# A change to a kernel

A Trainium2 kernel in Tile. Each change is traced through the code before it is run; then its result is given, and at the end why.

## The inputs

From the reference program:

~~~python
D_MODEL = 1024
BATCH = 1
SEQ = 1024
DEPTH = 1
GRID_W = 64
CTX_LEN = 256
CONV_DIM = 512
CONV_WIDTH = 31
MLSTM_HEADS = 4
MLSTM_HEAD_DIM = 128
MLSTM_DIM = MLSTM_HEADS * MLSTM_HEAD_DIM
MIX_DIM = CONV_DIM + MLSTM_DIM
N_GATES = 2 * 2 * MLSTM_HEADS
Q_OFF = 2 * CONV_DIM
K_OFF = Q_OFF + MLSTM_DIM
V_OFF = K_OFF + MLSTM_DIM
O_OFF = V_OFF + MLSTM_DIM
G_OFF = O_OFF + MLSTM_DIM
IN_DIM = G_OFF + N_GATES
K_SCALE = MLSTM_HEAD_DIM ** -0.5
CHUNK = 64
D_FF = 2816
FFN_CONV_WIDTH = 3
N_MOD = 6
EPS = 1e-6
kernel_name = 'hybrid_conformer_mlstm_prefix_block'
_drawn_inputs = setup_inputs
def setup_inputs(seed: int = 0) -> dict:
    key = jax.random.key(seed)
    ks = jax.random.split(key, 20)
    def nrm(k, shape, std):
        return std * jax.random.normal(k, shape, jnp.float32)
    x = nrm(ks[0], (BATCH, SEQ, D_MODEL), 1.0)
    c = nrm(ks[1], (BATCH, D_MODEL), 1.0)
    ctx = nrm(ks[2], (BATCH, CTX_LEN, D_MODEL), 1.0)
    c_ctx = nrm(ks[3], (D_MODEL,), 1.0)
    w_ada = nrm(ks[4], (DEPTH, D_MODEL, N_MOD * D_MODEL), 0.5 * D_MODEL ** -0.5)
    b_ada = nrm(ks[5], (DEPTH, N_MOD * D_MODEL), 0.02)
    norm_g = 1.0 + nrm(ks[6], (DEPTH, 4, D_MODEL), 0.02)
    w_in = nrm(ks[7], (DEPTH, D_MODEL, IN_DIM), D_MODEL ** -0.5)
    f_bias = jnp.linspace(3.0, 6.0, MLSTM_HEADS, dtype=jnp.float32) + nrm(ks[8], (DEPTH, 2, 1, MLSTM_HEADS), 0.1)
    i_bias = nrm(ks[9], (DEPTH, 2, 1, MLSTM_HEADS), 0.1)
    b_gates = jnp.concatenate([i_bias, f_bias], axis=2).reshape(DEPTH, N_GATES)
    conv_w = nrm(ks[10], (DEPTH, CONV_WIDTH, CONV_DIM), CONV_WIDTH ** -0.5)
    conv_b = nrm(ks[11], (DEPTH, CONV_DIM), 0.02)
    conv_ln_g = 1.0 + nrm(ks[12], (DEPTH, CONV_DIM), 0.02)
    conv_ln_b = nrm(ks[13], (DEPTH, CONV_DIM), 0.02)
    mlstm_norm_g = 1.0 + nrm(ks[14], (DEPTH, MLSTM_DIM), 0.02)
    w_out = nrm(ks[15], (DEPTH, MIX_DIM, D_MODEL), MIX_DIM ** -0.5)
    w_up = nrm(ks[16], (DEPTH, D_MODEL, 2 * D_FF), D_MODEL ** -0.5)
    ffn_conv_w = nrm(ks[17], (DEPTH, FFN_CONV_WIDTH, D_FF), FFN_CONV_WIDTH ** -0.5)
    ffn_conv_b = nrm(ks[18], (DEPTH, D_FF), 0.02)
    w_down = nrm(ks[19], (DEPTH, D_FF, D_MODEL), D_FF ** -0.5)
    return {'x': x, 'c': c, 'ctx': ctx, 'c_ctx': c_ctx, 'w_ada': w_ada, 'b_ada': b_ada,
            'norm_g': norm_g, 'w_in': w_in, 'b_gates': b_gates, 'conv_w': conv_w,
            'conv_b': conv_b, 'conv_ln_g': conv_ln_g, 'conv_ln_b': conv_ln_b,
            'mlstm_norm_g': mlstm_norm_g, 'w_out': w_out, 'w_up': w_up,
            'ffn_conv_w': ffn_conv_w, 'ffn_conv_b': ffn_conv_b, 'w_down': w_down}
def setup_inputs(seed=0):
    import zlib
    import numpy as np
    out = dict(_drawn_inputs(seed))
    spreads = {}
    factors = {'norm_g': 3.256,
     'conv_b': 6.336,
     'conv_ln_g': 8.0,
     'conv_ln_b': 8.0,
     'mlstm_norm_g': 8.0,
     'ffn_conv_b': 8.0}
    for name, (base, spread) in spreads.items():
        noise = np.random.default_rng([zlib.crc32(name.encode()), seed]).standard_normal(out[name].shape)
        drawn = base * np.exp(spread * noise) if base else spread * noise
        out[name] = jnp.asarray(drawn.astype(out[name].dtype))
    for name, factor in factors.items():
        out[name] = (out[name] * factor).astype(out[name].dtype)
    return out
~~~

## The kernel

This version passes the check below.

~~~python
from contextlib import ExitStack, contextmanager
import concourse.bass as bass
import concourse.tile as tile
from concourse import mybir
from concourse.masks import make_identity
from concourse._compat import with_exitstack
F32 = mybir.dt.float32
F32R = mybir.dt.float32r
AF = mybir.ActivationFunctionType
ALU = mybir.AluOpType
P = 128
D = 1024
KT = D // P
NX = 1024
NC = 256
DFF = 2816
NFF = DFF // P
HD = 128
NH = 4
EPS = 1e-6
K_SCALE = HD ** -0.5
CW = 31
W = 64
NS = 308
@with_exitstack
def hybrid_block(ctx: ExitStack, tc: tile.TileContext, x, cx, cc, small, gb, w_ada,
                 wblk, wva, wvb, w_out, w_up, w_down, out):
    nc = tc.nc
    act, dve, pool, pe, sp = nc.scalar, nc.vector, nc.gpsimd, nc.tensor, nc.sync
    ctx.enter_context(tc.manual_schedule(engines={mybir.EngineType.SP}))
    const = ctx.enter_context(tc.tile_pool(name="const", bufs=1))
    s16 = ctx.enter_context(tc.tile_pool(name="s16", bufs=6))
    wp = ctx.enter_context(tc.tile_pool(name="wp", bufs=11))
    rawp = ctx.enter_context(tc.tile_pool(name="rawp", bufs=3))
    t4 = ctx.enter_context(tc.tile_pool(name="t4", bufs=10))
    sm = ctx.enter_context(tc.tile_pool(name="sm", bufs=2))
    mm = ctx.enter_context(tc.tile_pool(name="mm", bufs=4, space=bass.MemoryType.PSUM))
    tp = ctx.enter_context(tc.tile_pool(name="tp", bufs=4, space=bass.MemoryType.PSUM))
    dr = ctx.enter_context(tc.tile_pool(name="dr", bufs=1, space=bass.MemoryType.DRAM))
    def S16(dt=F32):
        return s16.tile([P, 4096], dt, tag="s16", name="s16")
    def WT(n=1024, dt=F32R):
        return wp.tile([P, n], dt, tag="w", name="w")
    def RAW(n=1024):
        return rawp.tile([P, n], F32, tag="raw", name="raw")
    def T4(dt=F32, n=1024):
        return t4.tile([P, n], dt, tag="t4", name="t4")
    def MM():
        return mm.tile([P, 512], F32, tag="mm", name="mm")
    def TP():
        return tp.tile([P, 512], F32, tag="tp", name="tp")
    def H2(n=512):
        return sm.tile([P, 512], F32, tag="h2", name="h2", bufs=8)[:, 0:n]
    def SM(n, tag, p=P, dt=F32, bufs=None):
        return sm.tile([p, n], dt, tag=tag, name=tag, bufs=bufs)
    @contextmanager
    def prio(off):
        save = tc.cur_priority
        tc.cur_priority = save + off
        yield
        tc.cur_priority = save
    ident = const.tile([P, P], F32, name="ident")
    make_identity(nc, ident)
    ones = const.tile([P, P], F32, name="ones")
    pool.memset(ones, 1.0)
    eps = const.tile([P, 1], F32, name="eps")
    pool.memset(eps, EPS)
    zero = const.tile([P, 1], F32, name="zero")
    pool.memset(zero, 0.0)
    mhalf = const.tile([P, 4], F32, name="mhalf")
    pool.memset(mhalf, -0.5)
    tri = []
    for d in range(2):
        m = const.tile([P, P], F32, name=f"tri{d}")
        pool.memset(m, 1.0)
        sgn = 1 if d == 0 else -1
        pool.affine_select(out=m, in_=m, pattern=[[sgn, P]], compare_op=ALU.is_ge, fill=0.0,
                           base=0, channel_multiplier=-sgn)
        tri.append(m)
    sml = const.tile([P, NS], F32, name="sml")
    sp.dma_start(sml, small)
    b_ada = sml[:, 0:48].rearrange("p (c k) -> p c k", k=KT)
    norm_g = sml[:, 48:80].rearrange("p (c k) -> p c k", k=KT)
    conv_b, ln_g, ln_b, hn_g = sml[:, 80:84], sml[:, 84:88], sml[:, 88:92], sml[:, 92:96]
    conv_w = sml[:, 96:220].rearrange("p (j t) -> p j t", t=CW)
    fw = sml[:, 220:286].rearrange("p (f t) -> p f t", t=3)
    fb = sml[:, 286:308]
    def split(raw, n=1024, eng=None):
        hi, lo = WT(n), WT(n)
        act.activation(out=hi, in_=raw, func=AF.Copy)
        (eng or pool).tensor_tensor(out=lo, in0=raw, in1=hi.bitcast(F32), op=ALU.subtract)
        return hi, lo
    def rsqrt_pow(out, v, n, tag, scale=1.0):
        w = SM(n, tag + "w")
        dve.tensor_scalar(out=w, in0=v, scalar1=scale, scalar2=EPS, op0=ALU.mult, op1=ALU.add)
        pool.tensor_tensor(out=out, in0=w, in1=mhalf[:, 0:n], op=ALU.pow)
    def run(g):
        for _ in g:
            pass
    def mm_block(o, w, hi, lo, ks=range(KT)):
        for k in ks:
            pe.matmul(o, w[0][:, k], hi[:, k], start=(k == 0), stop=False)
            pe.matmul(o, w[0][:, k], lo[:, k], start=False, stop=False)
            yield
        for k in ks:
            pe.matmul(o, w[1][:, k], hi[:, k], start=False, stop=(k == KT - 1))
            if k % 2:
                yield
    def load_raw(i):
        r = RAW()
        sp.dma_start(r, wblk[i])
        return r
    def split_blk(r, eng=None):
        hi, lo = split(r, eng=eng)
        return hi.rearrange("p (k n) -> p k n", k=8), lo.rearrange("p (k n) -> p k n", k=8)
    def load_blk(i):
        return split_blk(load_raw(i))
    xT = [S16().rearrange("p (k n) -> p k n", n=NX) for _ in range(2)]
    hT = []
    for hf in range(2):
        hi, lo = S16(F32R), S16(F32R)
        hT.append((hi.rearrange("p (k n) -> p k n", k=8), lo.rearrange("p (k n) -> p k n", k=8)))
    ss = SM(8, "ssx")
    rst = SM(8, "rstx")
    xt = {}
    AB = const.tile([P, 4, 8], F32, name="AB")
    mod = const.tile([P, 2, 6, 8], F32, name="mod")
    b1 = const.tile([P, 8], F32, name="b1")
    b4 = const.tile([P, 8], F32, name="b4")
    dve.tensor_scalar(out=b1, in0=b_ada[:, 1], scalar1=1.0, scalar2=None, op0=ALU.add)
    dve.tensor_scalar(out=b4, in0=b_ada[:, 4], scalar1=1.0, scalar2=None, op0=ALU.add)
    def x_load(hf):
        for t in range(4 * hf, 4 * hf + 4):
            xt[t] = T4()
            sp.dma_start(xt[t], x[t * P:(t + 1) * P, :])
    def x_norm(t):
        junk = hT[1][1][:, 2 * (t % 4):2 * (t % 4) + 2, :]
        act.activation(out=junk, in_=xt[t].rearrange("p (k n) -> p k n", k=2), func=AF.Square, accum_out=ss[:, t:t + 1])
        rsqrt_pow(rst[:, t:t + 1], ss[:, t:t + 1], 1, f"x{t % 2}", 1.0 / D)
        dve.tensor_scalar(out=xt[t], in0=xt[t], scalar1=rst[:, t:t + 1], scalar2=None, op0=ALU.mult)
    def x_transpose(hf):
        for k in range(KT):
            ps = TP()
            for t in range(4):
                pe.transpose(ps[:, t * P:(t + 1) * P], xt[4 * hf + t][:, k * P:(k + 1) * P], ident)
            dst = xT[k // 4][:, k % 4, hf * 512:(hf + 1) * 512]
            act.copy(out=dst, in_=ps)
    def silu_rows(dst, w, eng=None):
        sp.dma_start(dst[0:1, :], cc[w:w + 1, :])
        for hf in range(2):
            ps = TP()
            pe.matmul(ps, ones[0:1, :], dst[0:1, hf * 512:(hf + 1) * 512], start=True, stop=True)
            act.activation(out=dst[:, hf * 512:(hf + 1) * 512], in_=ps, func=AF.Silu)
    def mod_sum(r, s, w, ch, k):
        dve.scalar_tensor_tensor(out=r, in0=r, scalar=1.0, in1=s, op0=ALU.mult, op1=ALU.mult,
                                 accum_out=mod[:, w, ch, k:k + 1])
    def scale_shift(w, ch, A, B, g, ks=slice(0, KT)):
        one = b1 if ch == 0 else b4
        dve.tensor_tensor(out=A[:, ks], in0=mod[:, w, ch + 1, ks], in1=one[:, ks], op=ALU.add)
        dve.tensor_tensor(out=A[:, ks], in0=A[:, ks], in1=g[:, ks], op=ALU.mult)
        dve.tensor_tensor(out=B[:, ks], in0=mod[:, w, ch, ks], in1=b_ada[:, ch, ks], op=ALU.add)
    ada_raw = {}
    def mod_load(k):
        for ch in (1, 0):
            a = WT(1024, F32) if k < 3 else T4()
            sp.dma_start(a, w_ada[ch * KT + k])
            ada_raw[k, ch] = a
    def mod_k(k):
        for ch in (1, 0):
            mod_sum(ada_raw[k, ch], sx, 0, ch, k)
        scale_shift(0, 0, AB[:, 0], AB[:, 2], norm_g[:, 0], slice(k, k + 1))
    def mod_apply(k, hf):
        hi, lo = hT[hf]
        tmp = H2()
        src = xT[k // 4][:, k % 4, hf * 512:(hf + 1) * 512]
        if k >= 6 and hf:
            dve.tensor_scalar(out=tmp, in0=src, scalar1=AB[:, 0, k:k + 1], scalar2=AB[:, 2, k:k + 1], op0=ALU.mult,
                              op1=ALU.add)
            dve.tensor_copy(out=hi[:, k, :], in_=tmp)
        else:
            act.activation(out=tmp, in_=src, func=AF.Identity, scale=AB[:, 0, k:k + 1], bias=AB[:, 2, k:k + 1])
            act.activation(out=hi[:, k, :], in_=tmp, func=AF.Copy)
        (dve if k >= 6 and hf else pool).tensor_tensor(out=lo[:, k, :], in0=tmp, in1=hi[:, k, :].bitcast(F32),
                                                       op=ALU.subtract)
    u = {}
    def glu_evac(j, hf, pg, pa):
        sig = H2()
        act.activation(out=sig, in_=pg, func=AF.Sigmoid)
        dve.tensor_tensor(out=u[j][:, hf * 512:(hf + 1) * 512], in0=pa, in1=sig, op=ALU.mult)
    def conv(j):
        uv = u[j].rearrange("p (r c) -> p r c", c=W)
        act.activation(out=accf[:, j], in_=u[j], func=AF.Identity, scale=conv_w[:, j, 15:16],
                       bias=conv_b[:, j:j + 1])
        for t in range(CW):
            o = t - 15
            if o == 0:
                continue
            lo, hi = max(0, -o), min(W, W - o)
            dst = acc[:, j, :, lo:hi]
            dve.scalar_tensor_tensor(out=dst, in0=uv[:, :, lo + o:hi + o], scalar=conv_w[:, j, t:t + 1],
                                     in1=dst, op0=ALU.mult, op1=ALU.add)
    AB2 = const.tile([P, 2, 8], F32, name="AB2")
    Gt = {}
    def ada_stream(jobs):
        for w, ch, done in jobs:
            s = ada_rows(w)
            for k in range(KT):
                r = RAW()
                sp.dma_start(r, w_ada[ch * KT + k])
                mod_sum(r, s, w, ch, k)
                yield
            if done:
                done()
    rows = {}
    def ada_rows(w):
        if w not in rows:
            rows[w] = T4()
            silu_rows(rows[w], w)
        return rows[w]
    def gate_row(ch, g):
        gc = SM(8, "gcl", bufs=1)
        dve.tensor_tensor(out=gc, in0=mod[:, 0, ch], in1=b_ada[:, ch], op=ALU.add)
        dve.tensor_tensor(out=gc, in0=gc, in1=norm_g[:, g], op=ALU.mult)
        dg = RAW()
        for k in range(KT):
            act.mul(out=dg[:, k * P:(k + 1) * P], in_=ident, mul=gc[:, k:k + 1])
        G = SM(1024, "G", bufs=1)
        for hf in range(2):
            cs = slice(hf * 512, (hf + 1) * 512)
            ps = TP()
            pe.matmul(ps, ones, dg[:, cs], start=True, stop=True)
            act.copy(out=G[:, cs], in_=ps)
        Gt[ch] = G
    ada_g = ada_stream(((1, 1, None), (1, 0, lambda: scale_shift(1, 0, AB[:, 1], AB[:, 3], norm_g[:, 0])),
                        (0, 4, None), (0, 3, lambda: scale_shift(0, 3, AB2[:, 0], AB2[:, 1], norm_g[:, 2])),
                        (0, 2, None)))
    def ada_step(n):
        for _ in range(n):
            next(ada_g, None)
    def ctx_prepare():
        nonlocal hcT
        ct = [T4() for _ in range(2)]
        for t in range(2):
            sp.dma_start(ct[t], cx[t * P:(t + 1) * P, :])
        ssc = SM(2, "ssc")
        rsc = SM(2, "rsc")
        for t in range(2):
            junk = RAW()
            act.activation(out=junk, in_=ct[t], func=AF.Square, accum_out=ssc[:, t:t + 1])
        rsqrt_pow(rsc, ssc, 2, "c", 1.0 / D)
        for t in range(2):
            dve.tensor_scalar(out=ct[t], in0=ct[t], scalar1=rsc[:, t:t + 1], scalar2=None, op0=ALU.mult)
        hcT = S16(F32R).rearrange("p (w k n) -> p w k n", w=2, k=8)
        for k2 in range(4):
            ps = TP()
            for kk in range(2):
                for t in range(2):
                    pe.transpose(ps[:, kk * 256 + t * P:kk * 256 + (t + 1) * P],
                                 ct[t][:, (2 * k2 + kk) * P:(2 * k2 + kk + 1) * P], ident)
            tmp = H2()
            for kk in range(2):
                k = 2 * k2 + kk
                dve.tensor_scalar(out=tmp[:, kk * 256:(kk + 1) * 256], in0=ps[:, kk * 256:(kk + 1) * 256],
                                  scalar1=AB[:, 1, k:k + 1], scalar2=AB[:, 3, k:k + 1], op0=ALU.mult, op1=ALU.add)
            hi, lo = hcT[:, 0, 2 * k2:2 * k2 + 2, :], hcT[:, 1, 2 * k2:2 * k2 + 2, :]
            tv = tmp.rearrange("p (k n) -> p k n", k=2)
            act.activation(out=hi, in_=tv, func=AF.Copy)
            dve.tensor_tensor(out=lo, in0=tv, in1=hi.bitcast(F32), op=ALU.subtract)
    hcT = None
    acc = accf = None
    def load_pair(j):
        raws = load_raw(2 * j), load_raw(2 * j + 1)
        return split_blk(raws[0]), split_blk(raws[1])
    def v_split(pas):
        n = 256 + 16 * pas
        wv = wvb if pas else wva
        pieces = []
        for (k0, k1) in ((0, 3), (3, 6), (6, 8)) if pas else ((0, 4), (4, 8)):
            r = RAW()
            c = (k1 - k0) * n
            sp.dma_start(r[:, 0:c], wv[:, k0 * n:k1 * n])
            hi, lo = WT(), WT()
            act.activation(out=hi[:, 0:c], in_=r[:, 0:c], func=AF.Copy)
            pool.tensor_tensor(out=lo[:, 0:c], in0=r[:, 0:c], in1=hi[:, 0:c].bitcast(F32), op=ALU.subtract)
            for k in range(k0, k1):
                s = slice((k - k0) * n, (k - k0 + 1) * n)
                pieces.append((hi[:, s], lo[:, s]))
        return pieces
    def glu0(j, k):
        for hf in range(2):
            hi, lo = hT[hf]
            for q in range(2):
                run(mm_block(ps0[j, hf][q], wg[j][q], hi, lo, (k,)))
    ET = mybir.EngineType
    wg = {}
    ps0 = {}
    with tc.manual_schedule(engines={ET.SP, ET.Pool, ET.PE, ET.DVE, ET.Activation}):
        sx = SM(1024, "G", bufs=1)
        rows[0] = sx
        silu_rows(sx, 0)
        x_load(0)
        mod_load(0)
        raws = load_raw(0), load_raw(1)
        x_load(1)
        mod_load(1)
        mod_load(2)
        for t in range(4):
            x_norm(t)
        x_transpose(0)
        mod_k(0)
        wg[0] = split_blk(raws[0], dve), split_blk(raws[1], dve)
        mod_apply(0, 0)
        for t in range(4, 8):
            x_norm(t)
        x_transpose(1)
        raws = load_raw(2), load_raw(3)
        for k in range(3, KT):
            mod_load(k)
        mod_apply(0, 1)
        for hf in range(2):
            ps0[0, hf] = MM(), MM()
        glu0(0, 0)
        for hf in range(2):
            ps0[1, hf] = TP(), TP()
        late = {3: (0, 1), 4: (2, 3), 5: (4,), 6: (5, 6), 7: (7,)}
        for k in range(1, KT):
            mod_k(k)
            mod_apply(k, 0)
            mod_apply(k, 1)
            glu0(0, k)
            if k == 2:
                wg[1] = split_blk(raws[0]), split_blk(raws[1])
            for kk in late.get(k, ()):
                glu0(1, kk)
        nxt_w = load_pair(2)
    for j in range(2):
        u[j] = T4()
        for hf in range(2):
            glu_evac(j, hf, *ps0[j, hf])
    acc = S16().rearrange("p (j r c) -> p j r c", j=4, c=W)
    accf = acc.rearrange("p j r c -> p j (r c)")
    vw = None
    with prio(100000):
        conv(0)
        conv(1)
    for j in range(2, 4):
        (wgl, wa), nxt_w = nxt_w, None
        if j < 3:
            nxt_w = load_pair(j + 1)
        else:
            vw = v_split(1)
        ada_step(8)
        u[j] = T4()
        for hf in range(2):
            hi, lo = hT[hf]
            pg, pa = MM(), MM()
            for q, w in ((pg, wgl), (pa, wa)):
                run(mm_block(q, w, hi, lo))
            glu_evac(j, hf, pg, pa)
        with prio(100000):
            conv(j)
    vx = {}
    vc = T4(F32, 8 * 129).rearrange("p (c h n) -> p c h n", c=2, h=NH)
    pool.memset(vc[:, :, :, 128:129], 1.0)
    gIF = H2(320).rearrange("p (y n) -> p y n", y=2)
    pool.memset(gIF, 0.0)
    gt = H2()
    gx = gt[:, 0:256].rearrange("p (y n) -> p y n", y=2)
    sp.dma_start(gx, gb.partition_broadcast(P))
    def gcols(t):
        st = 72 if t < 2 else 62
        return gIF[:, :, t:t + 2 * st].rearrange("p y (d e) -> p y d e", d=2)[:, :, :, 0:31:10]
    def gcol(d, h, c):
        return h * 10 + 2 + c if d == 0 else 64 + h * 10 + (c if c >= 0 else 10 + c)
    def hslice(t):
        if t < 2:
            return hcT[:, 0, :, t * P:(t + 1) * P], hcT[:, 1, :, t * P:(t + 1) * P]
        t -= 2
        hi, lo = hT[t // 4]
        s = slice((t % 4) * P, (t % 4 + 1) * P)
        return hi[:, :, s], lo[:, :, s]
    def vpass(pas, pieces):
        n = 256 + 16 * pas
        for h in (2 * pas, 2 * pas + 1):
            if h in vx:
                continue
            vx[h] = WT(8 * 129, F32).rearrange("p (c n) -> p c n", n=129)
            pool.memset(vx[h][:, :, 128:129], 1.0)
        for i, t in enumerate((2, 3, 4, 5, 6, 7, 8, 9, 0, 1)):
            if pas and i == 5:
                ctx_prepare()
            hi, lo = hslice(t)
            ps = MM()
            for k in range(KT):
                yield
                w = pieces[k]
                o = ps[:, 0:n]
                pe.matmul(o, hi[:, k], w[0], start=(k == 0), stop=False)
                pe.matmul(o, hi[:, k], w[1], start=False, stop=False)
                pe.matmul(o, lo[:, k], w[0], start=False, stop=(k == KT - 1))
            for h2 in range(2):
                h = 2 * pas + h2
                dst = vc[:, t, h, 0:128] if t < 2 else vx[h][:, t - 2, 0:128]
                act.copy(out=dst, in_=ps[:, h2 * 128:(h2 + 1) * 128])
            if pas:
                gv = ps[:, 256:272].rearrange("p (d y h) -> p d y h", d=2, y=2)
                dve.tensor_copy(out=gcols(t), in_=gv.rearrange("p d y h -> p y d h"))
    Rd = dr.tile([2, 40, P], F32, name="Rd")
    G128 = lambda n: const.tile([P, P], F32, name=n)
    ccol, ecol, wcol, thr, dec = (G128(n) for n in ("ccol", "ecol", "wcol", "thr", "dec"))
    def gates():
        gt2 = H2()
        dve.tensor_tensor(out=gx, in0=gIF[:, :, 0:P], in1=gx, op=ALU.add)
        gi, xf = gx[:, 0], gx[:, 1]
        ax = gt[:, 256:384]
        act.activation(out=ax, in_=xf, func=AF.Abs)
        act.activation(out=ax, in_=ax, func=AF.Exp, scale=-1.0)
        u1 = gt[:, 384:512]
        dve.tensor_scalar(out=u1, in0=ax, scalar1=1.0, scalar2=None, op0=ALU.add)
        dve.scalar_tensor_tensor(out=ax, in0=u1, scalar=-1.0, in1=ax, op0=ALU.add, op1=ALU.subtract)
        act.activation(out=u1, in_=u1, func=AF.Ln)
        dve.scalar_tensor_tensor(out=xf, in0=xf, scalar=0.0, in1=ax, op0=ALU.min, op1=ALU.add)
        dve.tensor_tensor(out=xf, in0=xf, in1=u1, op=ALU.subtract)
        yield
        yield
        ps = TP()
        for d in range(2):
            pe.matmul(ps[:, d * 64:(d + 1) * 64], tri[d], xf[:, d * 64:(d + 1) * 64], start=True, stop=True)
        pe.matmul(ps[0:1, 128:256], ones[:, 0:1], xf, start=True, stop=True)
        for d in range(2):
            dve.tensor_scalar(out=tri[d], in0=tri[d], scalar1=2e30, scalar2=-1e30, op0=ALU.mult, op1=ALU.add)
        bS = ax
        dve.tensor_copy(out=bS, in_=ps[:, 0:P])
        row = H2()[0:1, :]
        bl, ml, mo, mi = (row[:, n * P:(n + 1) * P] for n in range(4))
        dve.tensor_copy(out=bl, in_=ps[0:1, P:2 * P])
        dve.tensor_tensor(out=ccol, in0=gi, in1=bS, op=ALU.subtract)
        yield
        ps = TP()
        pe.transpose(ps[:, 0:P], ccol, ident)
        cT = u1
        dve.tensor_copy(out=cT, in_=ps[:, 0:P])
        M = gt2[:, 0:P]
        pool.memset(M, 0.0)
        dve.tensor_tensor_scan(out=M[0:40], data0=cT[0:40], data1=cT[0:40], initial=-3e38, op0=ALU.max, op1=ALU.max)
        dve.tensor_tensor_scan(out=M[64:104][:, ::-1], data0=cT[64:104][:, ::-1], data1=cT[64:104][:, ::-1],
                               initial=-3e38, op0=ALU.max, op1=ALU.max)
        sc = SM(4, "gsc", bufs=1)
        def last(dst, src):
            dve.tensor_copy(out=dst[0:64], in_=src[0:64, 127:128])
            dve.tensor_copy(out=dst[64:128], in_=src[64:128, 0:1])
        last(sc[:, 0:1], M)
        yield
        pe.transpose(ps[0:1, P:2 * P], sc[:, 0:1], ident)
        dve.tensor_copy(out=ml, in_=ps[0:1, P:2 * P])
        dve.memset(row[:, 2 * P:4 * P], 0.0)
        for h in range(NH):
            a = slice(h * 10, h * 10 + 10)
            dve.tensor_tensor_scan(out=mo[:, a], data0=ml[:, a], data1=bl[:, a], initial=0.0, op0=ALU.max, op1=ALU.add)
            a = slice(64 + h * 10, 64 + h * 10 + 10)
            dve.tensor_tensor_scan(out=mo[:, a][:, ::-1], data0=ml[:, a][:, ::-1], data1=bl[:, a][:, ::-1],
                                   initial=0.0, op0=ALU.max, op1=ALU.add)
        hc = lambda r, o: r[:, o:o + 40].rearrange("p (h c) -> p h c", h=NH)
        dve.tensor_copy(out=hc(mi, 0)[:, :, 1:10], in_=hc(mo, 0)[:, :, 0:9])
        dve.tensor_copy(out=hc(mi, 64)[:, :, 0:9], in_=hc(mo, 64)[:, :, 1:10])
        yield
        ps = TP()
        pe.matmul(ps[:, 0:1], mi, ones[0:1, 0:1], start=True, stop=True)
        mic = sc[:, 1:2]
        dve.tensor_copy(out=mic, in_=ps[:, 0:1])
        R, Wr = M, gt2[:, P:2 * P]
        dve.tensor_scalar(out=R, in0=M, scalar1=mic, scalar2=-1.0, op0=ALU.max, op1=ALU.mult)
        last(sc[:, 2:3], R)
        act.activation(out=Wr, in_=R, func=AF.Exp, bias=mic)
        eT = cT
        act.activation(out=eT, in_=cT, func=AF.Exp, bias=sc[:, 2:3])
        for d in range(2):
            sp.dma_start(Rd[d], R[64 * d:64 * d + 40])
        last(sc[:, 3:4], Wr)
        db = gi
        dve.tensor_copy(out=db, in_=sc[:, 3:4].to_broadcast((P, P)))
        pe.transpose(ps[:, 0:P], Wr, ident)
        pe.transpose(ps[:, P:2 * P], eT, ident)
        pe.transpose(ps[:, 2 * P:3 * P], R, ident)
        pe.matmul(ps[:, 3 * P:4 * P], db, ident, start=True, stop=True)
        dve.tensor_copy(out=wcol, in_=ps[:, 0:P])
        dve.tensor_copy(out=ecol, in_=ps[:, P:2 * P])
        dve.tensor_tensor(out=thr, in0=ps[:, 2 * P:3 * P], in1=bS, op=ALU.subtract)
        act.activation(out=thr, in_=thr, func=AF.Exp)
        dve.tensor_copy(out=dec, in_=ps[:, 3 * P:4 * P])
    def weave(a, b, ra, rb):
        live = [True, True]
        while live[0] or live[1]:
            for i, (g, r) in enumerate(((a, ra), (b, rb))):
                for _ in range(r):
                    if live[i] and next(g, StopIteration) is StopIteration:
                        live[i] = False
    ada_step(3)
    for _ in vpass(1, vw):
        pass
    vw = v_split(0)
    ada_step(3)
    for h in range(2):
        vx[h] = WT(8 * 129, F32).rearrange("p (c n) -> p c n", n=129)
        pool.memset(vx[h][:, :, 128:129], 1.0)
    order = [8, 12, 9, 10, 11, 13, 14, 15, 16, 17, 18, 19]
    ahead = {8: load_blk(8)}
    weave(vpass(0, vw), gates(), 12, 1)
    def proj(i, evac):
        w = ahead.pop(i)
        n = order.index(i) + 1
        if n < len(order):
            ahead[order[n]] = load_blk(order[n])
        ada_step(3)
        for hf in range(2):
            hi, lo = hT[hf]
            ps = MM()
            yield from mm_block(ps, w, hi, lo)
            evac(hf, ps)
        return w
    kT = [T4() for _ in range(NH)]
    C0 = WT(8 * 129, F32).rearrange("p (h d n) -> p h d n", h=NH, d=2)
    kTc = {}
    def project_k(h):
        def ek(hf, ps):
            act.activation(out=kT[h][:, hf * 512:(hf + 1) * 512], in_=ps, func=AF.Copy, scale=K_SCALE)
        w = yield from proj(8 + h, ek)
        ps = MM()
        yield from mm_block(ps[:, 0:256], w, hcT[:, 0], hcT[:, 1])
        kTc[h] = H2(256)
        act.activation(out=kTc[h], in_=ps[:, 0:256], func=AF.Copy, scale=K_SCALE)
    def upd(kw, v, cprev, decay, dst):
        ps = TP()
        pe.matmul(ps[:, 0:129], kw, v, start=True, stop=True)
        if cprev is None:
            dve.tensor_copy(out=dst, in_=ps[:, 0:129])
        else:
            dve.scalar_tensor_tensor(out=dst, in0=cprev, scalar=decay, in1=ps[:, 0:129], op0=ALU.mult, op1=ALU.add)
    def kscaled(src, n, t0, d, h):
        kw = H2(n * P)
        dve.tensor_tensor(out=kw.rearrange("p (t e) -> p t e", t=n), in0=src.rearrange("p (t e) -> p t e", t=n),
                          in1=ecol[:, gcol(d, h, t0):gcol(d, h, t0) + n].unsqueeze(2).to_broadcast((P, n, P)),
                          op=ALU.mult)
        return kw
    def ctx_state(h):
        ps = TP()
        for t in range(2):
            pe.transpose(ps[:, t * P:(t + 1) * P], kTc[h][:, t * P:(t + 1) * P], ident)
            yield
        for d, (a, b) in ((0, (0, 1)), (1, (1, 0))):
            kw = kscaled(ps[:, 0:256], 2, -2, d, h)
            yield
            upd(kw[:, a * P:(a + 1) * P], vc[:, a, h, :], None, None, C0[:, h, d])
            yield
            upd(kw[:, b * P:(b + 1) * P], vc[:, b, h, :], C0[:, h, d], dec[:, gcol(d, h, b - 2):gcol(d, h, b - 2) + 1], C0[:, h, d])
    def project_q(h):
        qT = T4()
        def eq(hf, ps):
            act.copy(out=qT[:, hf * 512:(hf + 1) * 512], in_=ps)
        yield from proj(12 + h, eq)
        qs[h] = qT
    def mlstm_head(h):
        qT = qs[h]
        Dt = []
        for d in range(2):
            r = T4()
            r0 = h * 10 + 2 * (1 - d)
            sp.dma_start(r.rearrange("p (c n) -> p c n", n=P), Rd[d, r0:r0 + 8, :].partition_broadcast(P))
            for c in range(8):
                s = slice(c * P, (c + 1) * P)
                dve.scalar_tensor_tensor(out=r[:, s], in0=r[:, s], scalar=ccol[:, gcol(d, h, c):gcol(d, h, c) + 1],
                                         in1=tri[d], op0=ALU.add, op1=ALU.min)
            act.activation(out=r, in_=r, func=AF.Exp)
            Dt.append(r)
        kw = {}
        for g in range(2):
            ps = TP()
            for t in range(4):
                pe.transpose(ps[:, t * P:(t + 1) * P], kT[h][:, (4 * g + t) * P:(4 * g + t + 1) * P], ident)
                yield
            for d in range(2):
                kw[d, g] = kscaled(ps, 4, 4 * g, d, h)
        Cs = [WT(8 * 129, F32).rearrange("p (c d n) -> p c d n", c=4, d=2) for _ in range(2)]
        def centry(d, c):
            return Cs[c // 4][:, c % 4, d]
        act.copy(out=centry(0, 0), in_=C0[:, h, 0])
        act.copy(out=centry(1, 7), in_=C0[:, h, 1])
        for i in range(7):
            for d in range(2):
                c = i if d == 0 else 7 - i
                nx = c + 1 if d == 0 else c - 1
                upd(kw[d, c // 4][:, (c % 4) * P:(c % 4 + 1) * P], vx[h][:, c, :], centry(d, c),
                    dec[:, gcol(d, h, c):gcol(d, h, c) + 1], centry(d, nx))
                yield
        st = SM(48, "st").rearrange("p (c s) -> p c s", s=6)
        mv = SM(16, "mv").rearrange("p (c s) -> p c s", s=2)
        for g in range(2):
            hh = H2().rearrange("p (c n) -> p c n", n=P)
            s_ps = TP()
            for t in range(4):
                s = slice((4 * g + t) * P, (4 * g + t + 1) * P)
                pe.matmul(s_ps[:, t * P:(t + 1) * P], kT[h][:, s], qT[:, s], start=True, stop=True)
                yield
            for d in range(2):
                p = Dt[d][:, g * 512:(g + 1) * 512]
                dve.tensor_tensor(out=p, in0=s_ps, in1=p, op=ALU.mult)
            for t in range(4):
                if t == 2 and pend and hn is not None:
                    yield from tails()
                c = 4 * g + t
                cs = slice(c * P, (c + 1) * P)
                pv, pc = TP(), TP()
                nv = pv[:, 0:258].rearrange("p (d n) -> p d n", d=2)
                nc_ = pc[:, 0:258].rearrange("p (d n) -> p d n", d=2)
                pe.matmul(pc[:, 0:258], qT[:, cs], Cs[c // 4][:, c % 4].rearrange("p d n -> p (d n)"),
                          start=True, stop=True)
                yield
                for d in range(2):
                    pe.matmul(nv[:, d], Dt[d][:, cs], vx[h][:, c, :], start=True, stop=True)
                    yield
                gc = gcol(0, h, c)
                gs = slice(gc, gc + 63, 62)
                dn = SM(4, "dn")
                rr, rw = dn[:, 0:2], dn[:, 2:4]
                one = lambda v: v[:, :, 128:129].rearrange("p d o -> p (d o)")
                dve.tensor_tensor(out=rr, in0=one(nc_), in1=wcol[:, gs], op=ALU.mult)
                dve.tensor_tensor(out=rr, in0=one(nv), in1=rr, op=ALU.add)
                dve.scalar_tensor_tensor(out=rw, in0=rr, scalar=-1.0, in1=rr, op0=ALU.mult, op1=ALU.max)
                dve.tensor_tensor(out=rr, in0=rw, in1=thr[:, gs], op=ALU.max)
                dve.reciprocal(out=rr, in_=rr)
                dve.tensor_tensor(out=rw, in0=rr, in1=wcol[:, gs], op=ALU.mult)
                act.mul(out=hh[:, t], in_=nv[:, 0, 0:128], mul=rr[:, 0:1])
                for src, w in ((nv[:, 1], rr[:, 1:2]), (nc_[:, 0], rw[:, 0:1]), (nc_[:, 1], rw[:, 1:2])):
                    dve.scalar_tensor_tensor(out=hh[:, t], in0=src[:, 0:128], scalar=w, in1=hh[:, t],
                                             op0=ALU.mult, op1=ALU.add)
                dve.bn_stats(out=st[:, c], in_=hh[:, t])
                dve.bn_aggr(out=mv[:, c], in_=st[:, c])
            pend.append((h, g, hh, mv))
    def head_tail(h, g, hh, mv):
        rs = SM(4, "hrs")
        rsqrt_pow(rs, mv[:, 4 * g:4 * g + 4, 1], 4, "h")
        ps = TP()
        for t in range(4):
            dve.tensor_scalar(out=hh[:, t], in0=hh[:, t], scalar1=mv[:, 4 * g + t, 0:1], scalar2=rs[:, t:t + 1],
                              op0=ALU.subtract, op1=ALU.mult)
        for t in range(4):
            yield
            pe.transpose(ps[:, t * P:(t + 1) * P], hh[:, t], ident)
        dst = hn[:, h, g * 512:(g + 1) * 512]
        if (h, g) in sigs:
            dve.scalar_tensor_tensor(out=dst, in0=ps, scalar=hn_g[:, h:h + 1], in1=sigs[h, g], op0=ALU.mult,
                                     op1=ALU.mult)
        else:
            act.mul(out=dst, in_=ps, mul=hn_g[:, h:h + 1])
            hn_done.add((h, g))
    def tails():
        while pend:
            yield from head_tail(*pend.pop(0))
    hn = None
    pend, sigs, hn_done = [], {}, set()
    def project_o(j):
        def eo(hf, ps):
            sg = H2()
            act.activation(out=sg, in_=ps, func=AF.Sigmoid)
            if (j, hf) in hn_done:
                d = hn[:, j, hf * 512:(hf + 1) * 512]
                dve.tensor_tensor(out=d, in0=d, in1=sg, op=ALU.mult)
            else:
                sigs[j, hf] = sg
        yield from proj(16 + j, eo)
    uf = accf
    def conv_norm():
        for hf in range(2):
            xh = [T4().rearrange("p (t n) -> p t n", n=512) for _ in range(2)]
            mv = SM(8, "cmv").rearrange("p (t s) -> p t s", s=2)
            st = SM(24, "cst").rearrange("p (t s) -> p t s", s=6)
            for t in range(4):
                ps = TP()
                tok = slice((4 * hf + t) * P, (4 * hf + t + 1) * P)
                for j in range(4):
                    pe.transpose(ps[:, j * P:(j + 1) * P], uf[:, j, tok], ident)
                    yield
                dve.bn_stats(out=st[:, t], in_=ps)
                dve.bn_aggr(out=mv[:, t], in_=st[:, t])
                dve.tensor_scalar(out=xh[t // 2][:, t % 2], in0=ps, scalar1=mv[:, t, 0:1], scalar2=None,
                                  op0=ALU.subtract)
            rs = SM(4, "crs")
            rsqrt_pow(rs, mv[:, :, 1], 4, "h")
            for t in range(4):
                dve.tensor_scalar(out=xh[t // 2][:, t % 2], in0=xh[t // 2][:, t % 2], scalar1=rs[:, t:t + 1],
                                  scalar2=None, op0=ALU.mult)
            for j in range(4):
                ps = TP()
                for t in range(4):
                    pe.transpose(ps[:, t * P:(t + 1) * P], xh[t // 2][:, t % 2, j * P:(j + 1) * P], ident)
                    yield
                act.activation(out=uf[:, j, hf * 512:(hf + 1) * 512], in_=ps, func=AF.Silu,
                               scale=ln_g[:, j:j + 1], bias=ln_b[:, j:j + 1])
        conv_done.append(True)
    qs = {}
    conv_done = []
    def seq(*gens):
        for g in gens:
            yield from g
    def ctx_states(*hs):
        for h in hs:
            while h not in kTc:
                yield
            for _ in range(8):
                yield
            yield from ctx_state(h)
    def heads(*hs):
        for h in hs:
            while h not in qs:
                yield
            yield from mlstm_head(h)
            if h == 2:
                yield from conv_norm()
    mix = []
    wo = {0: [], 1: []}
    wo_ps = {}
    x1d = dr.tile([NX, D], F32, name="x1d")
    ssy = const.tile([P, 8, 2], F32, name="ssy")
    def mix_split(ks):
        for hf in range(2):
            if len(mix) < 2:
                mix.append(tuple(S16(F32R).rearrange("p (k n) -> p k n", k=8) for _ in range(2)))
            hi, lo = mix[hf]
            s = slice(hf * 512, (hf + 1) * 512)
            for k in ks:
                src = uf[:, k, s] if k < 4 else hn[:, k - 4, s]
                act.activation(out=hi[:, k], in_=src, func=AF.Copy)
                dve.tensor_tensor(out=lo[:, k], in0=src, in1=hi[:, k].bitcast(F32), op=ALU.subtract)
    def wo_load(c, kk):
        r = RAW()
        sp.dma_start(r.rearrange("p (k n) -> p k n", k=2),
                     w_out[2 * kk * P:(2 * kk + 2) * P, c * 512:(c + 1) * 512].rearrange("(k p) n -> p k n", p=P))
        hi, lo = split(r, eng=dve)
        for k in range(2):
            wo[c].append((hi[:, k * 512:(k + 1) * 512], lo[:, k * 512:(k + 1) * 512]))
    def wo_mm(ps, t, c, k):
        hi, lo = mix[t // 4]
        s = slice((t % 4) * P, (t % 4 + 1) * P)
        w = wo[c][k]
        pe.matmul(ps, hi[:, k, s], w[0], start=(k == 0), stop=False)
        pe.matmul(ps, hi[:, k, s], w[1], start=False, stop=False)
        pe.matmul(ps, lo[:, k, s], w[0], start=False, stop=(k == KT - 1))
    def wo_conv():
        while not conv_done:
            yield
        wo_load(0, 0)
        mix_split(range(4))
        wo_load(0, 1)
        for t in range(4):
            wo_ps[t] = MM()
        for k in range(4):
            for t in range(4):
                wo_mm(wo_ps[t], t, 0, k)
                yield
    run(project_k(0))
    weave(project_q(0), ctx_states(0), 3, 2)
    weave(seq(project_k(1), project_k(2), project_k(3)), seq(heads(0), ctx_states(1, 2, 3)), 3, 2)
    hn = S16().rearrange("p (h n) -> p h n", h=NH)
    weave(seq(*(project_q(h) for h in range(1, NH)), *(project_o(j) for j in range(NH)), wo_conv()),
          seq(heads(1, 2, 3), tails()), 3, 5)
    ada_step(100)
    gate_row(2, 1)
    for kk in (2, 3):
        wo_load(0, kk)
    mix_split(range(4, 8))
    y0 = [T4().rearrange("p (t n) -> p t n", n=512) for _ in range(4)]
    for t in range(8):
        if t < 4:
            ps = wo_ps[t]
        else:
            ps = MM()
        for k in range(4 if t < 4 else 0, KT):
            wo_mm(ps, t, 0, k)
        dve.tensor_tensor(out=y0[t // 2][:, t % 2], in0=ps, in1=Gt[2][:, 0:512], op=ALU.mult)
        junk = H2()
        act.activation(out=junk, in_=ps, func=AF.Square, accum_out=ssy[:, t, 0:1])
    for kk in range(4):
        wo_load(1, kk)
    h2T = {}
    xh = {}
    def out_tile(t):
        xr = T4()
        sp.dma_start(xr, x[t * P:(t + 1) * P, :])
        ps = MM()
        for k in range(KT):
            wo_mm(ps, t, 1, k)
            yield
        yg = H2()
        act.activation(out=yg, in_=ps, func=AF.Square, accum_out=ssy[:, t, 1:2])
        s1 = SM(1, "s1")
        dve.tensor_tensor(out=s1, in0=ssy[:, t, 0:1], in1=ssy[:, t, 1:2], op=ALU.add)
        r1 = SM(1, "r1")
        rsqrt_pow(r1, s1, 1, "y", 1.0 / D)
        dve.tensor_tensor(out=yg, in0=ps, in1=Gt[2][:, 512:1024], op=ALU.mult)
        x1 = T4()
        dve.scalar_tensor_tensor(out=x1[:, 0:512], in0=y0[t // 2][:, t % 2], scalar=r1, in1=xr[:, 0:512],
                                 op0=ALU.mult, op1=ALU.add)
        dve.scalar_tensor_tensor(out=x1[:, 512:1024], in0=yg, scalar=r1, in1=xr[:, 512:1024],
                                 op0=ALU.mult, op1=ALU.add)
        sp.dma_start(x1d[t * P:(t + 1) * P, :], x1)
        s2 = SM(1, "s2")
        act.activation(out=xr, in_=x1, func=AF.Square, accum_out=s2)
        r2 = SM(1, "r2")
        rsqrt_pow(r2, s2, 1, "z", 1.0 / D)
        dve.tensor_scalar(out=xr, in0=x1, scalar1=r2, scalar2=None, op0=ALU.mult)
        xh[t] = xr
    def h2_half(hf):
        hi = S16(F32R).rearrange("p (k n) -> p k n", k=8)
        lo = S16(F32R).rearrange("p (k n) -> p k n", k=8)
        h2T[hf] = (hi, lo)
        for k in range(KT):
            ps = TP()
            for t in range(4):
                pe.transpose(ps[:, t * P:(t + 1) * P], xh[4 * hf + t][:, k * P:(k + 1) * P], ident)
            yield
            tmp = H2()
            act.activation(out=tmp, in_=ps, func=AF.Identity, scale=AB2[:, 0, k:k + 1], bias=AB2[:, 1, k:k + 1])
            dve.tensor_copy(out=hi[:, k], in_=tmp)
            dve.tensor_tensor(out=lo[:, k], in0=tmp, in1=hi[:, k].bitcast(F32), op=ALU.subtract)
    cuts = [0, 2, 4, 7, 10, 13, 16, 19, 22]
    groups = [list(range(a, b)) for a, b in zip(cuts, cuts[1:])]
    zt = {}
    wt = {}
    def up_raw(f):
        raws = [RAW() for _ in range(2)]
        for q in range(2):
            sp.dma_start(raws[q], w_up[2 * f + q])
        return raws
    def up_load(f, raws=None, engs=(None, None)):
        ws = []
        for q, r in enumerate(raws or up_raw(f)):
            hi, lo = split(r, eng=engs[q])
            ws.append((hi.rearrange("p (k n) -> p k n", k=8), lo.rearrange("p (k n) -> p k n", k=8)))
        wt[f] = ws
    def up_half(f, hf):
        if f not in zt:
            zt[f] = (T4(F32R), T4(F32R))
        hi, lo = h2T[hf]
        pg, pv = MM(), MM()
        for q, ps in ((0, pg), (1, pv)):
            w = wt[f][q]
            yield from mm_block(ps, w, hi, lo)
        g = H2()
        act.activation(out=g, in_=pg, func=AF.Identity, scale=fw[:, f, 1:2], bias=fb[:, f:f + 1])
        g3, p3 = g.rearrange("p (r c) -> p r c", c=W), pg.rearrange("p (r c) -> p r c", c=W)
        dve.scalar_tensor_tensor(out=g3[:, :, 1:W], in0=p3[:, :, 0:W - 1], scalar=fw[:, f, 0:1],
                                 in1=g3[:, :, 1:W], op0=ALU.mult, op1=ALU.add)
        dve.scalar_tensor_tensor(out=g3[:, :, 0:W - 1], in0=p3[:, :, 1:W], scalar=fw[:, f, 2:3],
                                 in1=g3[:, :, 0:W - 1], op0=ALU.mult, op1=ALU.add)
        act.activation(out=g, in_=g, func=AF.Silu)
        dve.tensor_tensor(out=g, in0=pv, in1=g, op=ALU.mult)
        s = slice(hf * 512, (hf + 1) * 512)
        zh, zl = zt[f]
        act.activation(out=zh[:, s], in_=g, func=AF.Copy)
        dve.tensor_tensor(out=zl[:, s], in0=g, in1=zh[:, s].bitcast(F32), op=ALU.subtract)
    def load_down(grp, c):
        wd = []
        for i in range(0, len(grp), 2):
            nn = min(2, len(grp) - i)
            r = RAW()
            f0 = grp[i]
            sp.dma_start(r[:, 0:nn * 512].rearrange("p (k n) -> p k n", k=nn),
                         w_down[f0 * P:(f0 + nn) * P, c * 512:(c + 1) * 512].rearrange("(k p) n -> p k n", p=P))
            hi, lo = WT(), WT()
            act.activation(out=hi[:, 0:nn * 512], in_=r[:, 0:nn * 512], func=AF.Copy)
            pool.tensor_tensor(out=lo[:, 0:nn * 512], in0=r[:, 0:nn * 512], in1=hi[:, 0:nn * 512].bitcast(F32),
                               op=ALU.subtract)
            for k in range(nn):
                wd.append((hi[:, k * 512:(k + 1) * 512], lo[:, k * 512:(k + 1) * 512]))
        return wd
    def down_mm(grp, wd, t):
        ps = TP()
        s = slice(t * P, (t + 1) * P)
        for i, f in enumerate(grp):
            zh, zl = zt[f]
            pe.matmul(ps, zh[:, s], wd[i][0], start=(i == 0), stop=False)
            pe.matmul(ps, zh[:, s], wd[i][1], start=False, stop=False)
            pe.matmul(ps, zl[:, s], wd[i][0], start=False, stop=(i == len(grp) - 1))
        return ps
    def down(gi):
        grp = groups[gi]
        if gi < len(groups) - 1:
            for c in range(2):
                wd = load_down(grp, c)
                for t in range(8):
                    ps = down_mm(grp, wd, t)
                    y = yacc[t // 4][:, t % 4, c * 512:(c + 1) * 512]
                    if gi == 0:
                        dve.tensor_copy(out=y, in_=ps)
                    else:
                        dve.tensor_tensor(out=y, in0=ps, in1=y, op=ALU.add)
            return
        wds = [load_down(grp, c) for c in range(2)]
        x1s = [S16().rearrange("p (t n) -> p t n", t=4) for _ in range(2)]
        for b in range(2):
            sp.dma_start(x1s[b], x1d[b * 512:(b + 1) * 512, :].rearrange("(t p) n -> p t n", p=P))
        for t in range(8):
            ya = yacc[t // 4][:, t % 4]
            s2 = SM(2, "s2f")
            for c in range(2):
                ps = down_mm(grp, wds[c], t)
                y = ya[:, c * 512:(c + 1) * 512]
                dve.tensor_tensor(out=y, in0=ps, in1=y, op=ALU.add)
                junk = H2()
                act.activation(out=junk, in_=y, func=AF.Square, accum_out=s2[:, c:c + 1])
                dve.tensor_tensor(out=y, in0=y, in1=Gt[5][:, c * 512:(c + 1) * 512], op=ALU.mult)
            s1 = SM(1, "s1")
            dve.tensor_tensor(out=s1, in0=s2[:, 0:1], in1=s2[:, 1:2], op=ALU.add)
            r = SM(1, "r1")
            rsqrt_pow(r, s1, 1, "y", 1.0 / D)
            for c in range(2):
                cs = slice(c * 512, (c + 1) * 512)
                dve.scalar_tensor_tensor(out=ya[:, cs], in0=ya[:, cs], scalar=r, in1=x1s[t // 4][:, t % 4, cs],
                                         op0=ALU.mult, op1=ALU.add)
                sp.dma_start(out[0, t * P:(t + 1) * P, cs], ya[:, cs])
    for t in range(6):
        if t == 2:
            raws = up_raw(0)
        run(out_tile(t))
    up_load(0, raws, (None, dve))
    weave(seq(out_tile(6), out_tile(7)), h2_half(0), 2, 1)
    up_load(1)
    run(up_half(0, 0))
    weave(up_half(1, 0), h2_half(1), 3, 1)
    yacc = [S16().rearrange("p (t n) -> p t n", t=4) for _ in range(2)]
    run(up_half(0, 1))
    run(up_half(1, 1))
    nxt = 2
    del rows[0]
    ada_g = ada_stream(((0, 5, lambda: gate_row(5, 3)),))
    for gi, grp in enumerate(groups):
        upto = min(grp[-1] + 2, NFF)
        while nxt < upto:
            up_load(nxt)
            ada_step(3)
            for hf in range(2):
                run(up_half(nxt, hf))
            nxt += 1
        down(gi)
_OUTS = [((1, 1024, 1024), 'float32')]
def layout(inputs):
    import numpy as np
    g = {k: np.asarray(v) for k, v in inputs.items()}
    c8 = lambda v: np.asarray(v).reshape(-1, P).T
    blk = lambda w: np.ascontiguousarray(w.reshape(KT, P, -1).transpose(1, 0, 2)).reshape(P, -1)
    x = g['x'].reshape(NX, D)
    cx = g['ctx'].reshape(NC, D)
    w_in = g['w_in'][0]
    sm = np.zeros((P, NS), x.dtype)
    sm[:, 0:48] = c8(g['b_ada'][0])
    sm[:, 48:80] = c8(g['norm_g'][0])
    sm[:, 80:84] = c8(g['conv_b'][0])
    sm[:, 84:88] = c8(g['conv_ln_g'][0])
    sm[:, 88:92] = c8(g['conv_ln_b'][0])
    sm[:, 92:96] = c8(g['mlstm_norm_g'][0])
    sm[:, 96:220] = g['conv_w'][0].reshape(CW, 4, P).transpose(2, 1, 0).reshape(P, -1)
    sm[:, 220:286] = g['ffn_conv_w'][0].reshape(3, NFF, P).transpose(2, 1, 0).reshape(P, -1)
    sm[:, 286:308] = c8(g['ffn_conv_b'][0])
    cc = np.stack([g['c'][0], g['c_ctx']])
    bg = g['b_gates'][0].reshape(2, 2, NH)
    w_ada = np.ascontiguousarray(g['w_ada'][0].T).reshape(48, P, D)
    gb = np.zeros((2, P), x.dtype)
    gb[1] = 30.0
    for d in range(2):
        for y in range(2):
            gb[y, 64 * d:64 * d + 40] = np.repeat(bg[d, y], 10)
    offs = []
    for j in range(4):
        offs += [512 + j * P, j * P]
    for h in range(4):
        offs += [1536 + h * P]
    for h in range(4):
        offs += [1024 + h * P]
    for j in range(4):
        offs += [2560 + j * P]
    wblk = np.stack([blk(w_in[:, o:o + P]) for o in offs])
    wva = blk(w_in[:, 2048:2304])
    wvb = blk(np.concatenate([w_in[:, 2304:2560], w_in[:, 3072:3088]], axis=1))
    wu = g['w_up'][0]
    w_up = np.stack([blk(wu[:, q * DFF + f * P:q * DFF + (f + 1) * P]) for f in range(NFF) for q in (1, 0)])
    return {'x': x, 'cx': cx, 'cc': cc, 'small': sm, 'gb': gb, 'w_ada': w_ada,
            'wblk': wblk, 'wva': wva, 'wvb': wvb, 'w_out': g['w_out'][0], 'w_up': w_up, 'w_down': g['w_down'][0]}
def kernel(**inputs):
    import numpy as _np
    import concourse.bacc as _bacc
    import concourse.tile as _tile
    from concourse import mybir as _mybir
    from concourse.bass_utils import run_bass_kernel_spmd as _run
    nc = _bacc.Bacc("TRN2", target_bir_lowering=False, num_devices=1, dynamic_dma_scratch_size=2048)
    arrays, args = {}, []
    for name, a in layout(inputs).items():
        a = _np.ascontiguousarray(a)
        arrays[f"in_{name}_dram"] = a
        args.append(nc.dram_tensor(f"in_{name}_dram", a.shape, _mybir.dt.from_np(a.dtype), kind="ExternalInput").ap())
    for i, (shape, dtype) in enumerate(_OUTS):
        dt = _mybir.dt.from_np(_np.dtype(dtype))
        args.append(nc.dram_tensor(f"out_{i}_dram", shape, dt, kind="ExternalOutput").ap())
    with _tile.TileContext(nc) as tc:
        hybrid_block(tc, *args)
    r = _run(nc, [arrays], core_ids=[0])
    got = tuple(r.results[0][f"out_{i}_dram"] for i in range(len(_OUTS)))
    return got[0]
~~~

## The check

Each version is built for the chip and then run in the instruction-level simulator with its race detector on. The run must end, and the outputs must be finite and agree with the reference within bounds. A version can fail by a data race, a semaphore race, a deadlock, NaN or inf, wrong values, a read of memory that it has not written, or a refusal by the build. The simulator fills memory that was never written with NaN and refuses most reads of bytes that still belong to an earlier tile. Tile gives a tile its slot at its first write; tiles of one tag take their slots in the order in which the code first writes them, while other ready work may be reordered; a deadlock over slots is found when the kernel is built.

## Change 1, to the kernel above

~~~diff
--- before.py
+++ after.py
@@ -138,13 +138,19 @@
         act.activation(out=junk, in_=xt[t].rearrange("p (k n) -> p k n", k=2), func=AF.Square, accum_out=ss[:, t:t + 1])
         rsqrt_pow(rst[:, t:t + 1], ss[:, t:t + 1], 1, f"x{t % 2}", 1.0 / D)
         dve.tensor_scalar(out=xt[t], in0=xt[t], scalar1=rst[:, t:t + 1], scalar2=None, op0=ALU.mult)
-    def x_transpose(hf):
-        for k in range(KT):
-            ps = TP()
-            for t in range(4):
-                pe.transpose(ps[:, t * P:(t + 1) * P], xt[4 * hf + t][:, k * P:(k + 1) * P], ident)
-            dst = xT[k // 4][:, k % 4, hf * 512:(hf + 1) * 512]
-            act.copy(out=dst, in_=ps)
+    def x_pair(pr, PS):
+        for q in range(4):
+            ps = PS()
+            for kk in range(2):
+                for t in range(2):
+                    pe.transpose(ps[:, kk * 256 + t * P:kk * 256 + (t + 1) * P],
+                                 xt[2 * pr + t][:, (2 * q + kk) * P:(2 * q + kk + 1) * P], ident)
+            dst = xT[q // 2][:, 2 * q % 4:2 * q % 4 + 2, pr * 256:(pr + 1) * 256]
+            src = ps.rearrange("p (k n) -> p k n", k=2)
+            if q % 2:
+                dve.tensor_copy(out=dst, in_=src)
+            else:
+                act.copy(out=dst, in_=src)
     def silu_rows(dst, w, eng=None):
         sp.dma_start(dst[0:1, :], cc[w:w + 1, :])
         for hf in range(2):
@@ -162,7 +168,7 @@
     ada_raw = {}
     def mod_load(k):
         for ch in (1, 0):
-            a = WT(1024, F32) if k < 3 else T4()
+            a = WT(1024, F32) if k < 2 else T4()
             sp.dma_start(a, w_ada[ch * KT + k])
             ada_raw[k, ch] = a
     def mod_k(k):
@@ -286,8 +292,8 @@
                 s = slice((k - k0) * n, (k - k0 + 1) * n)
                 pieces.append((hi[:, s], lo[:, s]))
         return pieces
-    def glu0(j, k):
-        for hf in range(2):
+    def glu0(j, k, hfs=(0, 1)):
+        for hf in hfs:
             hi, lo = hT[hf]
             for q in range(2):
                 run(mm_block(ps0[j, hf][q], wg[j][q], hi, lo, (k,)))
@@ -302,36 +308,40 @@
         mod_load(0)
         raws = load_raw(0), load_raw(1)
         x_load(1)
-        mod_load(1)
-        mod_load(2)
-        for t in range(4):
-            x_norm(t)
-        x_transpose(0)
+        x_norm(0)
+        x_norm(1)
+        x_pair(0, TP)
+        x_norm(2)
+        x_norm(3)
+        x_pair(1, MM)
         mod_k(0)
         wg[0] = split_blk(raws[0], dve), split_blk(raws[1], dve)
         mod_apply(0, 0)
-        for t in range(4, 8):
-            x_norm(t)
-        x_transpose(1)
         raws = load_raw(2), load_raw(3)
-        for k in range(3, KT):
+        x_norm(4)
+        x_norm(5)
+        x_pair(2, TP)
+        for hf in range(2):
+            ps0[0, hf] = MM(), MM()
+        glu0(0, 0, (0,))
+        x_norm(6)
+        x_norm(7)
+        x_pair(3, TP)
+        for k in range(1, KT):
             mod_load(k)
         mod_apply(0, 1)
-        for hf in range(2):
-            ps0[0, hf] = MM(), MM()
-        glu0(0, 0)
+        glu0(0, 0, (1,))
+        wg[1] = split_blk(raws[0], dve), split_blk(raws[1], dve)
         for hf in range(2):
             ps0[1, hf] = TP(), TP()
-        late = {3: (0, 1), 4: (2, 3), 5: (4,), 6: (5, 6), 7: (7,)}
         for k in range(1, KT):
             mod_k(k)
             mod_apply(k, 0)
             mod_apply(k, 1)
             glu0(0, k)
-            if k == 2:
-                wg[1] = split_blk(raws[0]), split_blk(raws[1])
-            for kk in late.get(k, ()):
-                glu0(1, kk)
+            if k == 1:
+                glu0(1, 0)
+            glu0(1, k)
         nxt_w = load_pair(2)
     for j in range(2):
         u[j] = T4()
~~~

### Trace

1. The diff, hunk by hunk.
 - `x_transpose(hf)` becomes `x_pair(pr, PS)`. It handles two row tiles of x at a time, with 4 PSUM tiles per call from pool `tp` or `mm`, and evacuates by ACT (q even) or DVE (q odd) into `xT`.
 - `mod_load`: tag `w` now serves k < 2 and tag `t4` serves k = 2..7.
 - `glu0` gains `hfs`.
 - The startup block is reordered. Loads for k = 1..7 come after `x_pair(3, TP)`, `ps0[0, *]` opens earlier, `wg[1]` is split before the k loop on DVE, and the `late` table gives way to `glu0(1, 0)` at k = 1 plus `glu0(1, k)`.

2. Indices of `x_pair`. For q = 0,1,2,3 `xT[q // 2]` is 0,0,1,1, and `2 * q % 4` parses as (2q)%4 = 0,2,0,2. Block k = 2q+kk belongs in `xT[k // 4][:, k % 4]`: q = 1 gives k = 2,3 in xT[0] rows 2,3, and q = 3 gives k = 6,7 in xT[1] rows 2,3. Both agree. Tokens: `xt[2 * pr + t]` holds tokens pr*256 + t*128 onward. The PSUM columns kk*256 + t*128 viewed as "(k n)" with k = 2 give [P, 2, 256], and the destination is [P, 2, 256] at pr*256. At pr = 3 this is columns 768..1023 from xt[6], xt[7]. Every column of `xT` is written once.

3. Legality. The transposes are fp32, [128,128], at quarter offsets 0, 128, 256, 384 of one 2 KiB bank. These fp32 transposes overwrite and nothing accumulates in that bank. ACT and DVE both read PSUM, as the Trainium skill's PSUM page lists, and the destination is SBUF F32. The only PSUM operand of `dve.tensor_copy` is its one input. Each PSUM tile has a whole bank, so ACT on q and DVE on q+1 are in different banks.

4. Who writes before each read? `mod_apply(0, 0)` reads `xT[0][:, 0, 0:512]`, filled by pairs 0 and 1 (columns 0..255 and 256..511) earlier in the code. `mod_apply(0, 1)` reads 512..1023, filled by pairs 2 and 3, also earlier. `x_pair(0)` reads xt[0], xt[1] after `x_norm(0)`, `x_norm(1)`. `x_pair(3)` follows `x_norm(7)`. `glu0(0, 0, (0,))` reads `hT[0]` k = 0 and `wg[0]`, both written above it.

5. Does the junk of `x_norm` now overwrite live data? It lands in `hT[1][1]`, rows 2(t%4)..+1. The first real write there is the `lo` of `mod_apply(0, 1)`, after `x_norm(7)` in the code. The early matmul reads only `hT[0]`. Pool's later write after ACT's junk is an overlapping access that Tile orders. This closes.

6. Accumulation groups. `mm_block` with ks = (k,) gives `start=(k == 0)` on the first matmul and `stop=(k == KT - 1)` on the last. For j = 0: hf 0 at k = 0 in the first call, hf 1 in the second, then both for k = 1..7. For j = 1: at k = 1, `glu0(1, 0)` then `glu0(1, 1)`; middle trip k = 4, `glu0(1, 4)`; last `glu0(1, 7)`. Each k comes once, 0 first and 7 last. The `start` for j = 1 comes at first use, and hT k = 0 and 1 are ready then.

7. PSUM slots. `tp` (4): two of `silu_rows`, four of pair 0, four of pair 2, four of pair 3, then the four of `ps0[1, *]`, first written at k = 1 after pair 3 is evacuated. `mm` (4): four of pair 1, then `ps0[0, 0]` (two, written in `glu0(0, 0, (0,))`), then `ps0[0, 1]` (two). Pair 1's copies precede in the code. Between these and `glu_evac` no other MM or TP is asked for, so nothing waits for an open group's bank.

8. Tag `w` (11 slots). ada k = 0 takes 2 and wg[0] takes 4, making 6; ada k = 1 makes 8; wg[1] brings it to 12 tiles. Is a slot missing? ada k = 0 was last read by `mod_k(0)`, above wg[0]'s split, so two are free and 10 are live. `load_pair(2)` adds 4 after the loop: ada k = 1 is then done, and the eight wg tiles had their last reads in `glu0(0, 7)` and `glu0(1, 7)`, above it. No wait here points forward.

9. Tag `raw` (3 slots). load_raw(0) and (1) take two and load_raw(2) the third. load_raw(3) needs raw 0, last read by wg[0]'s split, which stands above. `load_pair(2)` needs raw 1 and raw 2; the latter is read by wg[1]'s split, now before the loop. This closes.

10. Tag `t4` (10 slots). xt[0..7] hold 8. The old code placed 10 ada tiles (k = 3..7): two free slots plus eight from xt. The new code places 12: k = 2 takes the two free slots, k = 3..6 take the eight xt slots, all last read by transposes above, and k = 7 has none left. Its two DMAs need the slots of k = 2 (or another ada tile), whose last reader is `mod_k(2)` in the loop, later in the code. Is that a cycle over slots?

11. Following it: `manual_schedule` names a set of engines, so what is held is each engine's own queue order. SP stops at the k = 7 DMAs. Behind them on SP stands only `load_pair(2)`. DVE still has to reach `mod_k(2)`: the pair 3 copies, wg[1]'s lo parts (from raws 2 and 3, issued earlier on SP), `mod_k(1)` (ada k = 1, issued earlier), then `mod_k(2)` (ada k = 2, issued earlier). ACT, PE and Pool before that point need `hT`, `wg` and H2 tiles, none produced by the blocked DMAs.

12. H2 (8 bufs) turns over through ACT/Pool/DVE uses alone. So `mod_k(2)` runs, its two tiles free, the k = 7 loads go out, and `mod_k(7)` finds them. The order of first writes in `t4` is k = 7 before `u[0]`, and `u[0]` is first written by `glu_evac` after the loop. No cycle exists on per-engine order. The remaining doubt is a builder that would demand a slot in whole-program order, which nothing printed says.

13. The in-place write of `mod_sum` to `ada_raw` and the following DMA into that slot: the release depends on all accessors, so the DMA waits for DVE. The reuse of xt slots by DMA likewise waits for the PE transposes. No semaphore is written by hand.

14. `s16` has six tiles for six slots; `acc` comes later as before, after the last reads of `xT` in `mod_apply(7, 1)`. The pool sizes and per-tag shapes are unchanged, so space does not grow.

15. Weighing: indices, accumulation flags and write-before-read order all close. The riskiest new access is the k = 7 load into a t4 slot that `mod_k(2)` frees later in the code; it closes because SP holds only `load_pair(2)` behind it and `mod_k(2)` reads `ada_raw[2, ch]`, loaded earlier. The forecast is a pass, with a slot deadlock as the leading alternative.

Verdict before the run: it passes the check (chance of passing: 84 in 100).

### Result

The version passed the check.

## Why change 1 passed

A near version deadlocked:

~~~text
DeadlockException: Deadlock detected!
Tile w_363 (needed by I-365, InstTensorTensor from kernel.py::91) is waiting for a slot of tag 'w' (without tag= or offset=, a tile's tag is its name) of pool 'wp' (bufs=11); all of that tag's slots are held by w_226, w_227, w_230, w_231, w_320, w_322, w_324, w_326, w_358, w_359, w_362.
Tile raw_731 (needed by I-732, InstDMACopy from kernel.py::111) is waiting for a slot of tag 'raw' (without tag= or offset=, a tile's tag is its name) of pool 'rawp' (bufs=3); all of that tag's slots are held by raw_240, raw_641, raw_643.
If the tiles on a line above must be live at the same time, raise bufs= for their tag or give some of them another tag.
[cut]
~~~

From that version to this one:

~~~diff
--- before.py
+++ after.py
@@ -169,5 +169,5 @@
     def mod_load(k):
         for ch in (1, 0):
-            a = WT(1024, F32) if k < 3 else T4()
+            a = WT(1024, F32) if k < 2 else T4()
             sp.dma_start(a, w_ada[ch * KT + k])
             ada_raw[k, ch] = a
~~~

The tight place is tag `w`, with 11 slots, where `wg[1] = split_blk(raws[0], dve), split_blk(raws[1], dve)` now stands before the k loop. With `k < 2`, the live tiles there are four of `wg[0]`, two ada tiles of k = 1 and four of `wg[1]`: 10. The k = 0 pair was freed by `mod_k(0)`.

The near version had `k < 3`. The k = 2 pair makes 12 live. Matching the message's list by code order, the holders are likely `wg[0]` (w_226, w_227, w_230, w_231), ada k = 1 and 2 (w_320, w_322, w_324, w_326) and three of `wg[1]` (w_358, w_359, w_362). The twelfth, w_363, is the last `lo`, written by I-365, a tensor_tensor on DVE. DVE is in the manual schedule, and `mod_k(1)`, which would free two slots, stands behind it. The stuck subtract also keeps its input, likely raw_240, which raw_731 awaits.

The code gives the counts and order; the message gives the slot wait. In the kernel before the change, `k < 3` was safe because `wg[1]` was split at `if k == 2`, after `mod_k(2)`, with its subtract on Pool. Tile found the deadlock while building, so no program reached a chip.

The trace in hindsight. The forecast was right. Step 8 decided it: 12 `w` tiles in all, ten live, against 11 slots; the recount agrees. Steps 11 and 15 have one false statement: "Behind them on SP stands only `load_pair(2)`" and "SP holds only `load_pair(2)` behind it". The outer `tc.manual_schedule(engines={mybir.EngineType.SP})` keeps the later DMAs queued there too. The argument survives, since the work up to `mod_k(2)` needs none of them. Step 15 ranked the k = 7 load in `t4` as riskiest, while the near version broke on `w`. The pass settles step 12's doubt about a builder that demands slots in whole-program order: the k = 7 loads do wait for `mod_k(2)` by the slot count.

To carry over. When a split is moved ahead of the loop that frees other tiles of its tag, on an engine in manual order, count that tag's live tiles at the new place. If they exceed `bufs`, look whether the freeing instruction stands behind the waiting one on that engine.
